# A change to a kernel

A Trainium2 kernel in Tile. Each change is traced through the code before it is run; then its result is given, and at the end why.

## The inputs

From the reference program:

~~~python
D_MODEL = 2048
BATCH = 1
SEQ = 256
DEPTH = 2
HEAD_DIM = 128
MIX_WIDTH = D_MODEL
N_HEADS_A = MIX_WIDTH // (2 * HEAD_DIM)
N_HEADS_B = MIX_WIDTH // (2 * HEAD_DIM)
N_HEADS_C = MIX_WIDTH // HEAD_DIM
N_KV_C = N_HEADS_C // 4
GRID_W = 64
NA_ROW_WIN = 8
NA_COL_WIN = 16
DILATED_BRANCHES = ((128, 1), (512, 4), (2048, 16))
C_RADIUS = 128
BAND_BLOCK = 128
D_FF = 4 * D_MODEL
NORM_EPS = 1e-6
NEG_INF = -1e30
kernel_name = "hybrid_natten_dilated_swa_encoder"
_drawn_inputs = setup_inputs
def setup_inputs(seed: int = 0) -> dict:
    key = jax.random.key(seed)
    ks = jax.random.split(key, 13)
    n_even = (DEPTH + 1) // 2
    n_odd = DEPTH // 2
    d = D_MODEL
    w_even_in = 3 * (N_HEADS_A + N_HEADS_B) * HEAD_DIM
    w_odd_in = (N_HEADS_C + 2 * N_KV_C) * HEAD_DIM
    f32 = jnp.float32
    return {
        'x': jax.random.normal(ks[0], (BATCH, SEQ, d), f32),
        'attn_norm': 1.0 + 0.02 * jax.random.normal(ks[1], (DEPTH, d), f32),
        'mlp_norm': 1.0 + 0.02 * jax.random.normal(ks[2], (DEPTH, d), f32),
        'w_mlp_in': jax.random.normal(ks[3], (DEPTH, d, D_FF), f32) * d ** -0.5,
        'w_mlp_out': jax.random.normal(ks[4], (DEPTH, D_FF, d), f32) * D_FF ** -0.5,
        'even_w_in': jax.random.normal(ks[5], (n_even, d, w_even_in), f32) * d ** -0.5,
        'even_rpb': 0.5 * jax.random.normal(ks[6], (n_even, N_HEADS_A, 2 * NA_ROW_WIN - 1, 2 * NA_COL_WIN - 1), f32),
        'even_w_out': jax.random.normal(ks[7], (n_even, MIX_WIDTH, d), f32) * MIX_WIDTH ** -0.5,
        'odd_w_qkv': jax.random.normal(ks[8], (n_odd, d, w_odd_in), f32) * d ** -0.5,
        'odd_sink': jax.random.normal(ks[9], (n_odd, N_HEADS_C), f32),
        'odd_w_out': jax.random.normal(ks[10], (n_odd, MIX_WIDTH, d), f32) * MIX_WIDTH ** -0.5,
        'final_norm': 1.0 + 0.02 * jax.random.normal(ks[11], (d,), f32),
    }
def setup_inputs(seed=0):
    import zlib
    import numpy as np
    out = dict(_drawn_inputs(seed))
    spreads = {}
    factors = {'attn_norm': 5.169, 'odd_sink': 2.797, 'final_norm': 2.896}
    for name, (base, spread) in spreads.items():
        noise = np.random.default_rng([zlib.crc32(name.encode()), seed]).standard_normal(out[name].shape)
        drawn = base * np.exp(spread * noise) if base else spread * noise
        out[name] = __import__('jax').numpy.asarray(drawn.astype(out[name].dtype))
    for name, factor in factors.items():
        out[name] = (out[name] * factor).astype(out[name].dtype)
    return out
~~~

## The kernel

This version passes the check below.

~~~python
from contextlib import ExitStack
import concourse.bass as bass
import concourse.tile as tile
from concourse import mybir
from concourse.masks import make_identity
from concourse._compat import with_exitstack
F32 = mybir.dt.float32
F32R = mybir.dt.float32r
AF = mybir.ActivationFunctionType
ALU = mybir.AluOpType
AX = mybir.AxisListType
PSUM = bass.MemoryType.PSUM
P = 128
T = 256
D = 2048
KT = D // P
FF = 8192
NH = 16
NKV = 4
GRID = 64
NEG = -1e30
EPS = 1e-6
SCALE = 128.0 ** -0.5
TW = 384
def slopes(n):
    return [2.0 ** (-8.0 * (i + 1) / n) for i in range(n)]
@with_exitstack
def encoder(ctx: ExitStack, tc: tile.TileContext, a: dict, outT: bass.AP):
    nc = tc.nc
    const = ctx.enter_context(tc.tile_pool(name="const", bufs=1))
    raw = ctx.enter_context(tc.tile_pool(name="raw", bufs=3))
    whi = ctx.enter_context(tc.tile_pool(name="whi", bufs=5))
    wlo = ctx.enter_context(tc.tile_pool(name="wlo", bufs=5))
    work = ctx.enter_context(tc.tile_pool(name="work", bufs=3))
    norm = ctx.enter_context(tc.tile_pool(name="norm", bufs=1))
    acc_ps = ctx.enter_context(tc.tile_pool(name="acc_ps", bufs=3, space=PSUM))
    aux_ps = ctx.enter_context(tc.tile_pool(name="aux_ps", bufs=1, space=PSUM))
    xs = const.tile([P, KT, T], F32, name="xs")
    g = const.tile([P, 5, KT], F32, name="g")
    nc.scalar.dma_start(g, a["gains"])
    for i in range(4):
        nc.scalar.dma_start(xs[:, 4 * i:4 * i + 4, :], a["xT"][:, 4 * i:4 * i + 4, :])
    u = const.tile([P, KT, 2, T], F32R, name="u")
    tabs = const.tile([P, 3, TW], F32, name="tabs")
    nc.gpsimd.dma_start(tabs, a["tabs"])
    mask_a = const.tile([P, GRID], F32, name="mask_a")
    nc.gpsimd.dma_start(mask_a, a["mask_a"])
    sink = const.tile([P, NH], F32, name="sink")
    nc.gpsimd.dma_start(sink, a["sink"].partition_broadcast(P))
    ident = const.tile([P, P], F32, name="ident")
    make_identity(nc, ident)
    ones = const.tile([P, P], F32, name="ones")
    nc.vector.memset(ones, 1.0)
    ssq = const.tile([P, T], F32, name="ssq")
    rb = const.tile([P, T], F32, name="rb")
    rb2 = const.tile([P, T], F32, name="rb2")
    def load_unit(src, pieces=2):
        r = raw.tile([P, KT, P], F32, name="r")
        parts = []
        n = KT // pieces
        for i in range(pieces):
            s = slice(i * n, (i + 1) * n)
            if pieces > 2 or i == 0:
                d = s if pieces > 2 else slice(0, KT)
                nc.sync.dma_start(r[:, d, :], src[:, d, :])
            h = whi.tile([P, KT // 2, P], F32R, name="h")
            l = wlo.tile([P, KT // 2, P], F32R, name="l")
            nc.scalar.activation(h[:, :n, :], r[:, s, :], AF.Copy)
            nc.vector.tensor_sub(l[:, :n, :], r[:, s, :], h[:, :n, :].bitcast(F32))
            parts.append((h, l))
        return parts, n
    def unit_matmuls(ps, src, act, first=True, last=True, pieces=2):
        parts, n = load_unit(src, pieces)
        for k in range(KT):
            h, l = parts[k // n]
            nc.tensor.matmul(ps, h[:, k % n, :], act[:, k].rearrange("p a t -> p (a t)"),
                             start=first and k == 0, stop=False)
            nc.tensor.matmul(ps[:, :T], l[:, k % n, :], act[:, k, 0, :],
                             start=False, stop=last and k == KT - 1)
    def joined(ps):
        t = work.tile([P, T], F32, name="t")
        nc.scalar.activation(t, ps[:, T:], AF.Copy)
        z = work.tile([P, T], F32, name="z")
        nc.vector.tensor_add(z, ps[:, :T], t)
        return z
    def split(hi, lo, src):
        nc.scalar.activation(hi, src, AF.Copy)
        nc.vector.tensor_sub(lo, src, hi.bitcast(F32))
    def prepare(k, which, first=False):
        x = xs[:, k, :]
        if which < 4:
            nc.scalar.activation(u[:, k, 0, :], x, AF.Copy, scale=g[:, which, k:k + 1])
            nc.vector.scalar_tensor_tensor(u[:, k, 1, :], x, g[:, which, k:k + 1],
                                           u[:, k, 0, :].bitcast(F32), op0=ALU.mult, op1=ALU.subtract)
        if k == 0:
            nc.scalar.activation(ssq, x, AF.Square)
        else:
            sq = work.tile([P, T], F32, name="sq")
            nc.scalar.activation(sq, x, AF.Square)
            nc.vector.tensor_add(ssq, ssq, sq)
    def finish_norm(squared):
        ps = aux_ps.tile([P, 512], F32, name="m_ps", bufs=2)
        nc.tensor.matmul(ps[:, :T], ones, ssq, start=True, stop=True)
        v = norm.tile([P, T], F32, name="v")
        nc.vector.tensor_scalar(v, ps[:, :T], 1.0 / D, EPS, op0=ALU.mult, op1=ALU.add)
        r0 = norm.tile([P, T], F32, name="r0")
        nc.scalar.activation(r0, v, AF.Ln)
        nc.scalar.activation(r0, r0, AF.Exp, scale=-0.5)
        e = norm.tile([P, T], F32, name="e")
        nc.vector.scalar_tensor_tensor(e, r0, -0.5, r0, op0=ALU.mult, op1=ALU.mult)
        nc.vector.tensor_mul(e, e, v)
        nc.vector.scalar_tensor_tensor(rb, e, 1.5, r0, op0=ALU.add, op1=ALU.mult)
        if squared:
            nc.vector.tensor_mul(rb2, rb, rb)
    def projected(src, scale, pool, name, bufs, pieces=1):
        ps = acc_ps.tile([P, 2 * T], F32, name="acc")
        unit_matmuls(ps, src, u, pieces=pieces)
        z = joined(ps)
        nc.vector.scalar_tensor_tensor(z, z, scale, rb, op0=ALU.mult, op1=ALU.mult)
        return z
    def to_parts(z, pool, name, bufs):
        w = pool.tile([P, 2, T], F32R, name=name, bufs=bufs)
        split(w[:, 0, :], w[:, 1, :], z)
        return w
    def to_rows(z, pool, name, bufs):
        ps = aux_ps.tile([P, 512], F32, name="m_ps", bufs=2)
        for j in range(2):
            nc.tensor.transpose(ps[:, j * P:(j + 1) * P], z[:, j * P:(j + 1) * P], ident)
        w = pool.tile([P, 2, T], F32R, name=name, bufs=bufs)
        split(w[:, 0, :], w[:, 1, :], ps[:, :T])
        return w
    def attend(pool, o, head, q, k, v, biases, sink_col=None):
        s_ps = aux_ps.tile([P, 2, T], F32, name="s_ps", bufs=2)
        for i in range(2):
            qs = slice(i * P, (i + 1) * P)
            for n, (x, y) in enumerate(((0, 0), (0, 1), (1, 0))):
                nc.tensor.matmul(s_ps[:, i, :], q[:, x, qs], k[:, y, :], start=n == 0, stop=n == 2)
        s = pool.tile([P, 2, T], F32, name="s", bufs=2)
        st = pool.tile([P, 8], F32, name="st", bufs=4)
        for i in range(2):
            nc.vector.tensor_tensor_reduce(s[:, i, :], s_ps[:, i, :], biases[i], -1.0, 3e38,
                                           ALU.add, ALU.min, st[:, i:i + 1])
        nm, den = st[:, 0:2], st[:, 2:4]
        if sink_col is not None:
            nc.vector.tensor_scalar(nm, nm, sink_neg[:, head:head + 1], None, op0=ALU.min)
            nc.vector.tensor_scalar(st[:, 4:6], nm, sink_col, None, op0=ALU.add)
            nc.scalar.activation(st[:, 6:8], st[:, 4:6], AF.Exp)
        e = s
        for i in range(2):
            nc.scalar.activation(e[:, i, :], s[:, i, :], AF.Exp, bias=st[:, i:i + 1], scale=-1.0,
                                 accum_out=st[:, 2 + i:3 + i])
        if sink_col is not None:
            nc.vector.tensor_add(den, den, st[:, 6:8])
        rd = pool.tile([P, 2], F32, name="rd", bufs=4)
        nc.vector.reciprocal(rd, den)
        pn = e
        for i in range(2):
            nc.vector.tensor_scalar(pn[:, i, :], e[:, i, :], rd[:, i:i + 1], None, op0=ALU.mult)
        p_ps = aux_ps.tile([P, 2, T], F32, name="p_ps", bufs=1)
        for j in range(2):
            for i in range(2):
                nc.tensor.transpose(p_ps[:, j, i * P:(i + 1) * P], pn[:, i, j * P:(j + 1) * P], ident)
        pt = pool.tile([P, 2, 2, T], F32R, name="pt", bufs=2)
        split(pt[:, 0], pt[:, 1], p_ps)
        o_ps = aux_ps.tile([P, 512], F32, name="m_ps", bufs=2)
        n = 0
        for j in range(2):
            js = slice(j * P, (j + 1) * P)
            for x, y in ((0, 0), (0, 1), (1, 0)):
                nc.tensor.matmul(o_ps[:, :T], v[:, x, js], pt[:, y, j, :], start=n == 0, stop=n == 5)
                n += 1
        split(o[:, head, 0, :], o[:, head, 1, :], o_ps[:, :T])
    def add_to_residual(ps, c, scale=None):
        z = joined(ps)
        if scale is not None:
            nc.vector.tensor_mul(z, z, scale)
        nc.vector.tensor_add(xs[:, c, :], xs[:, c, :], z)
    def project_out(w, o, which):
        for c in range(KT):
            ps = acc_ps.tile([P, 2 * T], F32, name="acc")
            unit_matmuls(ps, w[c], o)
            add_to_residual(ps, c)
            prepare(c, which)
    def toeplitz(pool, slope, which):
        t = pool.tile([P, TW], F32, name="toep", bufs=2)
        nc.vector.scalar_tensor_tensor(t, tabs[:, 0, :], -slope, tabs[:, which, :], op0=ALU.mult, op1=ALU.add)
        return [t[:, P - P * i:P - P * i + T] for i in range(2)]
    def mlp(layer, which_next):
        with tc.tile_pool(name=f"mlp{layer}", bufs=1) as pool:
            for b in range(2):
                hid = pool.tile([P, 2 * KT, 2, T], F32R, name="hid")
                for j in range(2 * KT):
                    ps = acc_ps.tile([P, 2 * T], F32, name="acc")
                    unit_matmuls(ps, a["w_mlp_in"][layer, b * 2 * KT + j], u)
                    z = joined(ps)
                    nc.vector.scalar_tensor_tensor(z, z, 0.0, z, op0=ALU.max, op1=ALU.mult)
                    split(hid[:, j, 0, :], hid[:, j, 1, :], z)
                    if b == 0 and j == 0:
                        finish_norm(True)
                for c in range(KT):
                    ps = acc_ps.tile([P, 2 * T], F32, name="acc")
                    for half in range(2):
                        unit_matmuls(ps, a["w_mlp_out"][layer, b, c, half], hid[:, half * KT:(half + 1) * KT],
                                     first=half == 0, last=half == 1)
                    add_to_residual(ps, c, rb2)
                    if b == 1:
                        prepare(c, which_next)
    for k in range(KT):
        prepare(k, 0)
    with tc.tile_pool(name="attn0", bufs=1) as pool:
        o = pool.tile([P, NH, 2, T], F32R, name="o")
        rel = pool.tile([P, 8, 6, GRID], F32, name="rel")
        for h in range(8):
            rev = pool.tile([P, 6, GRID], F32, name="rev", bufs=2)
            for r in range(2):
                src = bass.AP(tensor=a["rpb"].tensor, offset=a["rpb"].offset + h * 465 + (5 - r) * 31 - 48,
                              ap=[[1, GRID], [31, 6], [1, GRID]])
                nc.gpsimd.dma_start(rev[r * GRID:(r + 1) * GRID], src)
            nc.gpsimd.tensor_tensor(rel[:, h], rev[:, :, ::-1],
                                    mask_a[:, None, :].to_broadcast([P, 6, GRID]), op=ALU.add)
        w = a["even_w_in"]
        sl = slopes(8)
        for h in range(NH):
            base = h if h < 8 else 24 + h - 8
            z = []
            for i, sc in enumerate((SCALE, 1.0, 1.0)):
                ps = acc_ps.tile([P, 2 * T], F32, name="acc")
                unit_matmuls(ps, w[base + 8 * i], u, pieces=4 if h == 0 and i < 2 else 2)
                if h == 0 and i == 0:
                    finish_norm(False)
                zz = joined(ps)
                nc.vector.scalar_tensor_tensor(zz, zz, sc, rb, op0=ALU.mult, op1=ALU.mult)
                if i == 0:
                    q = to_parts(zz, pool, "q", 2)
                elif i == 1:
                    k = to_parts(zz, pool, "k", 2)
                else:
                    v = to_rows(zz, pool, "v", 2)
            if h < 8:
                biases = [rel[:, h, 2 - 2 * i:6 - 2 * i, :].rearrange("p j c -> p (j c)") for i in range(2)]
            else:
                biases = toeplitz(pool, sl[h - 8], 1)
            attend(pool, o, h, q, k, v, biases)
        project_out(a["even_w_out"], o, 1)
    mlp(0, 2)
    with tc.tile_pool(name="attn1", bufs=1) as pool:
        o = pool.tile([P, NH, 2, T], F32R, name="o")
        sink_neg = pool.tile([P, NH], F32, name="sink_neg")
        nc.vector.tensor_scalar(sink_neg, sink, -1.0, None, op0=ALU.mult)
        w = a["odd_w_qkv"]
        sl = slopes(16)
        def head_rows(col, sc):
            ps = acc_ps.tile([P, 2 * T], F32, name="acc")
            unit_matmuls(ps, w[col], u)
            if col == NH:
                finish_norm(False)
            zz = joined(ps)
            nc.vector.scalar_tensor_tensor(zz, zz, sc, rb, op0=ALU.mult, op1=ALU.mult)
            return zz
        for kv in range(NKV):
            k = to_parts(head_rows(NH + kv, 1.0), pool, "k", 2)
            v = to_rows(head_rows(NH + NKV + kv, 1.0), pool, "v", 2)
            for h in range(4 * kv, 4 * kv + 4):
                q = to_parts(head_rows(h, SCALE), pool, "q", 2)
                attend(pool, o, h, q, k, v, toeplitz(pool, sl[h], 2), sink[:, h:h + 1])
        project_out(a["odd_w_out"], o, 3)
    mlp(1, 4)
    finish_norm(False)
    with tc.tile_pool(name="fin", bufs=1) as pool:
        y = pool.tile([P, KT, T], F32, name="y")
        for k in range(KT):
            nc.vector.scalar_tensor_tensor(y[:, k, :], xs[:, k, :], g[:, 4, k:k + 1], rb,
                                           op0=ALU.mult, op1=ALU.mult)
            if k % 4 == 3:
                nc.sync.dma_start(outT[:, k - 3:k + 1, :], y[:, k - 3:k + 1, :])
def _tables(np):
    d = np.abs(np.arange(P)[:, None] - np.arange(TW)[None, :] + P)
    count = (d <= 64).astype(np.int64) + (d % 4 == 0) + (d % 16 == 0)
    tabs = np.zeros((P, 3, TW), np.float32)
    tabs[:, 0] = d
    tabs[:, 1] = np.where(count > 0, np.log(np.maximum(count, 1)), NEG)
    tabs[:, 2] = np.where(d <= 128, 0.0, NEG)
    c = np.arange(P) % GRID
    start = np.clip(c - 8, 0, GRID - 16)
    col = np.arange(GRID)[None, :]
    inside = (col >= start[:, None]) & (col < start[:, None] + 16)
    return tabs, np.where(inside, 0.0, NEG).astype(np.float32)
def _units(np, w):
    k, n = w.shape
    return np.ascontiguousarray(w.reshape(k // P, P, n // P, P).transpose(2, 1, 0, 3))
def kernel(**inputs):
    import numpy as np
    import concourse.bacc as bacc
    from concourse.bass_utils import run_bass_kernel_spmd
    x = {k: np.asarray(v) for k, v in inputs.items()}
    tabs, mask_a = _tables(np)
    gains = np.concatenate([np.stack([x["attn_norm"][i], x["mlp_norm"][i]]) for i in range(2)]
                           + [x["final_norm"][None]])
    host = {
        "xT": x["x"][0].T.reshape(KT, P, T).transpose(1, 0, 2),
        "gains": gains.reshape(5, KT, P).transpose(2, 0, 1),
        "tabs": tabs,
        "mask_a": mask_a,
        "rpb": x["even_rpb"][0][:, :, ::-1],
        "sink": x["odd_sink"][0],
        "even_w_in": _units(np, x["even_w_in"][0]),
        "even_w_out": _units(np, x["even_w_out"][0]),
        "odd_w_qkv": _units(np, x["odd_w_qkv"][0]),
        "odd_w_out": _units(np, x["odd_w_out"][0]),
        "w_mlp_in": np.stack([_units(np, x["w_mlp_in"][i]) for i in range(2)]),
        "w_mlp_out": np.ascontiguousarray(
            x["w_mlp_out"].reshape(2, 2, 2, KT, P, KT, P).transpose(0, 1, 5, 2, 4, 3, 6)),
    }
    nc = bacc.Bacc("TRN2", target_bir_lowering=False, num_devices=1)
    arrays, args = {}, {}
    for name, v in host.items():
        v = np.ascontiguousarray(v)
        arrays[f"in_{name}"] = v
        args[name] = nc.dram_tensor(f"in_{name}", v.shape, mybir.dt.from_np(v.dtype), kind="ExternalInput").ap()
    outT = nc.dram_tensor("outT", (P, KT, T), F32, kind="ExternalOutput").ap()
    with tile.TileContext(nc) as tc:
        encoder(tc, args, outT)
    r = run_bass_kernel_spmd(nc, [arrays], core_ids=[0])
    got = r.results[0]["outT"]
    return np.ascontiguousarray(got.transpose(1, 0, 2).reshape(1, D, T).transpose(0, 2, 1))
~~~

## The check

Each version is built for the chip and then run in the instruction-level simulator with its race detector on. The run must end, and the outputs must be finite and agree with the reference within bounds. A version can fail by a data race, a semaphore race, a deadlock, NaN or inf, wrong values, a read of memory that it has not written, or a refusal by the build. The simulator fills memory that was never written with NaN and refuses most reads of bytes that still belong to an earlier tile. Tile gives a tile its slot at its first write; tiles of one tag take their slots in the order in which the code first writes them, while other ready work may be reordered; a deadlock over slots is found when the kernel is built.

## Change 1, to the kernel above

~~~diff
--- before.py
+++ after.py
@@ -2,7 +2,6 @@
 import concourse.bass as bass
 import concourse.tile as tile
 from concourse import mybir
-from concourse.masks import make_identity
 from concourse._compat import with_exitstack
 F32 = mybir.dt.float32
 F32R = mybir.dt.float32r
@@ -28,251 +27,428 @@
 def encoder(ctx: ExitStack, tc: tile.TileContext, a: dict, outT: bass.AP):
     nc = tc.nc
     const = ctx.enter_context(tc.tile_pool(name="const", bufs=1))
-    raw = ctx.enter_context(tc.tile_pool(name="raw", bufs=3))
+    raw = ctx.enter_context(tc.tile_pool(name="raw", bufs=4))
     whi = ctx.enter_context(tc.tile_pool(name="whi", bufs=5))
     wlo = ctx.enter_context(tc.tile_pool(name="wlo", bufs=5))
     work = ctx.enter_context(tc.tile_pool(name="work", bufs=3))
-    norm = ctx.enter_context(tc.tile_pool(name="norm", bufs=1))
     acc_ps = ctx.enter_context(tc.tile_pool(name="acc_ps", bufs=3, space=PSUM))
     aux_ps = ctx.enter_context(tc.tile_pool(name="aux_ps", bufs=1, space=PSUM))
     xs = const.tile([P, KT, T], F32, name="xs")
+    u = const.tile([P, KT, 2, T], F32R, name="u")
     g = const.tile([P, 5, KT], F32, name="g")
-    nc.scalar.dma_start(g, a["gains"])
-    for i in range(4):
-        nc.scalar.dma_start(xs[:, 4 * i:4 * i + 4, :], a["xT"][:, 4 * i:4 * i + 4, :])
-    u = const.tile([P, KT, 2, T], F32R, name="u")
     tabs = const.tile([P, 3, TW], F32, name="tabs")
-    nc.gpsimd.dma_start(tabs, a["tabs"])
     mask_a = const.tile([P, GRID], F32, name="mask_a")
-    nc.gpsimd.dma_start(mask_a, a["mask_a"])
     sink = const.tile([P, NH], F32, name="sink")
-    nc.gpsimd.dma_start(sink, a["sink"].partition_broadcast(P))
+    sink_neg = const.tile([P, NH], F32, name="sink_neg")
     ident = const.tile([P, P], F32, name="ident")
-    make_identity(nc, ident)
     ones = const.tile([P, P], F32, name="ones")
-    nc.vector.memset(ones, 1.0)
+    eps = const.tile([P, 1], F32, name="eps")
     ssq = const.tile([P, T], F32, name="ssq")
     rb = const.tile([P, T], F32, name="rb")
     rb2 = const.tile([P, T], F32, name="rb2")
-    def load_unit(src, pieces=2):
-        r = raw.tile([P, KT, P], F32, name="r")
+    rcol = const.tile([P, 2], F32, name="rcol")
+    warmed = const.tile([P, 1], F32, name="warmed")
+    nc.scalar.dma_start(g, a["gains"])
+    nc.vector.memset(eps, EPS)
+    nc.vector.memset(ones, 1.0)
+    def warm(func):
+        nc.scalar.activation(warmed, eps, func)
+    warm(AF.Sqrt)
+    AHEAD = 1
+    HALF = KT // 2
+    pending_src = []
+    loaded = []
+    def load_piece(r, src, lo, n):
+        h = whi.tile([P, HALF, P], F32R, name="h")
+        l = wlo.tile([P, HALF, P], F32R, name="l")
+        nc.scalar.activation(h[:, :n, :], r[:, lo:lo + n, :], AF.Copy)
+        nc.vector.tensor_sub(l[:, :n, :], r[:, lo:lo + n, :], h[:, :n, :].bitcast(F32))
+        return h, l
+    def take_unit():
+        while pending_src and len(loaded) <= AHEAD:
+            src = pending_src.pop(0)
+            r = raw.tile([P, KT, P], F32, name="r")
+            nc.sync.dma_start(r, src)
+            loaded.append([load_piece(r, src, i * HALF, HALF) for i in range(2)])
+        return loaded.pop(0)
+    now = [0]
+    tasks = []
+    def later(steps, fn):
+        tasks.append((now[0] + steps, len(tasks), fn))
+        tasks.sort(key=lambda t: t[0])
+    def run_due():
+        while tasks and tasks[0][0] <= now[0]:
+            tasks.pop(0)[2]()
+    def tick():
+        now[0] += 1
+        run_due()
+    def finish_tasks():
+        while tasks:
+            now[0] = max(now[0], tasks[0][0])
+            run_due()
+    def k_range(ps, parts, act, ks, first=True, last=True, summed=False):
+        for k in ks:
+            h, l = parts[k // HALF]
+            start, stop = first and k == 0, last and k == KT - 1
+            if summed:
+                nc.tensor.matmul(ps[:, :T], h[:, k % HALF, :], act[:, k, 0, :], start=start, stop=False)
+                nc.tensor.matmul(ps[:, :T], h[:, k % HALF, :], act[:, k, 1, :], start=False, stop=False)
+            else:
+                nc.tensor.matmul(ps, h[:, k % HALF, :], act[:, k].rearrange("p a t -> p (a t)"),
+                                 start=start, stop=False)
+            nc.tensor.matmul(ps[:, :T], l[:, k % HALF, :], act[:, k, 0, :], start=False, stop=stop)
+            if k % 4 == 3:
+                tick()
+    def unit(done, act, srcs=1, summed=False):
+        ps = acc_ps.tile([P, 2 * T], F32, name="acc")
+        for i in range(srcs):
+            k_range(ps, take_unit(), act[:, i * KT:(i + 1) * KT], range(KT), i == 0, i == srcs - 1, summed)
+        done(ps)
+    def some_units(done, act):
+        ps = [acc_ps.tile([P, 2 * T], F32, name="acc") for _ in done]
         parts = []
-        n = KT // pieces
-        for i in range(pieces):
-            s = slice(i * n, (i + 1) * n)
-            if pieces > 2 or i == 0:
-                d = s if pieces > 2 else slice(0, KT)
-                nc.sync.dma_start(r[:, d, :], src[:, d, :])
-            h = whi.tile([P, KT // 2, P], F32R, name="h")
-            l = wlo.tile([P, KT // 2, P], F32R, name="l")
-            nc.scalar.activation(h[:, :n, :], r[:, s, :], AF.Copy)
-            nc.vector.tensor_sub(l[:, :n, :], r[:, s, :], h[:, :n, :].bitcast(F32))
-            parts.append((h, l))
-        return parts, n
-    def unit_matmuls(ps, src, act, first=True, last=True, pieces=2):
-        parts, n = load_unit(src, pieces)
-        for k in range(KT):
-            h, l = parts[k // n]
-            nc.tensor.matmul(ps, h[:, k % n, :], act[:, k].rearrange("p a t -> p (a t)"),
-                             start=first and k == 0, stop=False)
-            nc.tensor.matmul(ps[:, :T], l[:, k % n, :], act[:, k, 0, :],
-                             start=False, stop=last and k == KT - 1)
+        for i in range(len(done)):
+            parts.append(take_unit())
+            k_range(ps[i], parts[i], act, range(KT - 2))
+        if act is not u:
+            finish_tasks()
+        for i in range(len(done)):
+            k_range(ps[i], parts[i], act, range(KT - 2, KT))
+            done[i](ps[i])
     def joined(ps):
-        t = work.tile([P, T], F32, name="t")
+        t = work.tile([P, T], F32, name="t", bufs=2)
         nc.scalar.activation(t, ps[:, T:], AF.Copy)
-        z = work.tile([P, T], F32, name="z")
+        z = work.tile([P, T], F32, name="z", bufs=4)
         nc.vector.tensor_add(z, ps[:, :T], t)
         return z
     def split(hi, lo, src):
         nc.scalar.activation(hi, src, AF.Copy)
         nc.vector.tensor_sub(lo, src, hi.bitcast(F32))
-    def prepare(k, which, first=False):
-        x = xs[:, k, :]
-        if which < 4:
-            nc.scalar.activation(u[:, k, 0, :], x, AF.Copy, scale=g[:, which, k:k + 1])
-            nc.vector.scalar_tensor_tensor(u[:, k, 1, :], x, g[:, which, k:k + 1],
-                                           u[:, k, 0, :].bitcast(F32), op0=ALU.mult, op1=ALU.subtract)
+    def gained(k, which):
+        x, gk = xs[:, k, :], g[:, which, k:k + 1]
+        if which == 4:
+            nc.scalar.activation(x, x, AF.Copy, scale=gk)
+        else:
+            nc.scalar.activation(u[:, k, 0, :], x, AF.Copy, scale=gk)
+            nc.vector.scalar_tensor_tensor(u[:, k, 1, :], x, gk, u[:, k, 0, :].bitcast(F32),
+                                           op0=ALU.mult, op1=ALU.subtract)
+    def squares(k):
         if k == 0:
-            nc.scalar.activation(ssq, x, AF.Square)
+            nc.scalar.activation(ssq, xs[:, k, :], AF.Square)
         else:
-            sq = work.tile([P, T], F32, name="sq")
-            nc.scalar.activation(sq, x, AF.Square)
+            sq = work.tile([P, T], F32, name="sq", bufs=2)
+            nc.scalar.activation(sq, xs[:, k, :], AF.Square)
             nc.vector.tensor_add(ssq, ssq, sq)
-    def finish_norm(squared):
+    norm = {"ready": False, "waiting": []}
+    def finish_norm(last=None, to=None):
         ps = aux_ps.tile([P, 512], F32, name="m_ps", bufs=2)
-        nc.tensor.matmul(ps[:, :T], ones, ssq, start=True, stop=True)
-        v = norm.tile([P, T], F32, name="v")
-        nc.vector.tensor_scalar(v, ps[:, :T], 1.0 / D, EPS, op0=ALU.mult, op1=ALU.add)
-        r0 = norm.tile([P, T], F32, name="r0")
-        nc.scalar.activation(r0, v, AF.Ln)
-        nc.scalar.activation(r0, r0, AF.Exp, scale=-0.5)
-        e = norm.tile([P, T], F32, name="e")
+        parts = [ssq] if last is None else [ssq, last]
+        for j in range(2):
+            for n, part in enumerate(parts):
+                nc.tensor.matmul(ps[:, j:j + 1], part[:, j * P:(j + 1) * P], ones[:, 0:1],
+                                 start=n == 0, stop=n == len(parts) - 1)
+        r0, v, e = (work.tile([P, 2], F32, name=n, bufs=1) for n in ("r0", "v", "e"))
+        nc.scalar.activation(r0, ps[:, :2], AF.Sqrt, bias=eps, scale=1.0 / D)
+        nc.vector.tensor_scalar(v, ps[:, :2], 1.0 / D, EPS, op0=ALU.mult, op1=ALU.add)
+        nc.vector.reciprocal(r0, r0)
         nc.vector.scalar_tensor_tensor(e, r0, -0.5, r0, op0=ALU.mult, op1=ALU.mult)
         nc.vector.tensor_mul(e, e, v)
-        nc.vector.scalar_tensor_tensor(rb, e, 1.5, r0, op0=ALU.add, op1=ALU.mult)
-        if squared:
-            nc.vector.tensor_mul(rb2, rb, rb)
-    def projected(src, scale, pool, name, bufs, pieces=1):
-        ps = acc_ps.tile([P, 2 * T], F32, name="acc")
-        unit_matmuls(ps, src, u, pieces=pieces)
-        z = joined(ps)
-        nc.vector.scalar_tensor_tensor(z, z, scale, rb, op0=ALU.mult, op1=ALU.mult)
-        return z
-    def to_parts(z, pool, name, bufs):
-        w = pool.tile([P, 2, T], F32R, name=name, bufs=bufs)
-        split(w[:, 0, :], w[:, 1, :], z)
-        return w
-    def to_rows(z, pool, name, bufs):
-        ps = aux_ps.tile([P, 512], F32, name="m_ps", bufs=2)
+        nc.vector.scalar_tensor_tensor(rcol, e, 1.5, r0, op0=ALU.add, op1=ALU.mult)
+        diag = work.tile([P, 2, P], F32, name="diag", bufs=1)
         for j in range(2):
-            nc.tensor.transpose(ps[:, j * P:(j + 1) * P], z[:, j * P:(j + 1) * P], ident)
-        w = pool.tile([P, 2, T], F32R, name=name, bufs=bufs)
-        split(w[:, 0, :], w[:, 1, :], ps[:, :T])
-        return w
-    def attend(pool, o, head, q, k, v, biases, sink_col=None):
-        s_ps = aux_ps.tile([P, 2, T], F32, name="s_ps", bufs=2)
-        for i in range(2):
-            qs = slice(i * P, (i + 1) * P)
-            for n, (x, y) in enumerate(((0, 0), (0, 1), (1, 0))):
-                nc.tensor.matmul(s_ps[:, i, :], q[:, x, qs], k[:, y, :], start=n == 0, stop=n == 2)
-        s = pool.tile([P, 2, T], F32, name="s", bufs=2)
-        st = pool.tile([P, 8], F32, name="st", bufs=4)
-        for i in range(2):
-            nc.vector.tensor_tensor_reduce(s[:, i, :], s_ps[:, i, :], biases[i], -1.0, 3e38,
-                                           ALU.add, ALU.min, st[:, i:i + 1])
-        nm, den = st[:, 0:2], st[:, 2:4]
-        if sink_col is not None:
-            nc.vector.tensor_scalar(nm, nm, sink_neg[:, head:head + 1], None, op0=ALU.min)
-            nc.vector.tensor_scalar(st[:, 4:6], nm, sink_col, None, op0=ALU.add)
-            nc.scalar.activation(st[:, 6:8], st[:, 4:6], AF.Exp)
-        e = s
-        for i in range(2):
-            nc.scalar.activation(e[:, i, :], s[:, i, :], AF.Exp, bias=st[:, i:i + 1], scale=-1.0,
-                                 accum_out=st[:, 2 + i:3 + i])
-        if sink_col is not None:
-            nc.vector.tensor_add(den, den, st[:, 6:8])
-        rd = pool.tile([P, 2], F32, name="rd", bufs=4)
-        nc.vector.reciprocal(rd, den)
-        pn = e
-        for i in range(2):
-            nc.vector.tensor_scalar(pn[:, i, :], e[:, i, :], rd[:, i:i + 1], None, op0=ALU.mult)
-        p_ps = aux_ps.tile([P, 2, T], F32, name="p_ps", bufs=1)
+            nc.vector.tensor_scalar(diag[:, j, :], ident, rcol[:, j:j + 1], None, op0=ALU.mult)
+        def along():
+            out = aux_ps.tile([P, 512], F32, name="m_ps", bufs=2)
+            nc.tensor.matmul(out[:, :T], ones, diag.rearrange("p j t -> p (j t)"), start=True, stop=True)
+            to(out[:, :T])
+        return along
+    def norm_for_heads():
+        def to(r):
+            nc.vector.tensor_copy(rb, r)
+            norm["ready"] = True
+            while norm["waiting"]:
+                norm["waiting"].pop(0)()
+        later(2, finish_norm(to=to))
+        warm(AF.Exp)
+    def norm_for_mlp():
+        def to(r):
+            nc.scalar.activation(rb2, r, AF.Square)
+        later(2, finish_norm(to=to))
+        norm["ready"] = False
+    def head_parts(pool, name, bufs, scale, keep):
+        def done(ps):
+            z = joined(ps)
+            def rest():
+                nc.vector.scalar_tensor_tensor(z, z, scale, rb, op0=ALU.mult, op1=ALU.mult)
+                w = pool.tile([P, 2, T], F32R, name=name, bufs=bufs)
+                split(w[:, 0, :], w[:, 1, :], z)
+                keep.append(w)
+            if norm["ready"]:
+                rest()
+            else:
+                norm["waiting"].append(rest)
+        return done
+    def value_pair(pool, keep):
+        ps = acc_ps.tile([P, 2, T], F32, name="acc")
+        for half in range(2):
+            parts = take_unit()
+            for kk in range(HALF):
+                k = half * HALF + kk
+                h, l = (w.rearrange("p k c -> p (k c)")[:, (kk % 4) * T:(kk % 4 + 1) * T] for w in parts[kk // 4])
+                for j in range(2):
+                    js = slice(j * P, (j + 1) * P)
+                    for n, (x, y) in enumerate(((0, h), (0, l), (1, h))):
+                        nc.tensor.matmul(ps[:, j, :], u[:, k, x, js], y,
+                                         start=k == 0 and j == 0 and n == 0,
+                                         stop=k == KT - 1 and n == 2, skip_group_check=True)
+                if kk % 2 == 1:
+                    tick()
+        assert norm["ready"]
+        w = pool.tile([P, 2, 2, T], F32R, name="v", bufs=1)
         for j in range(2):
+            nc.scalar.activation(w[:, 0, j, :], ps[:, j, :], AF.Copy, scale=rcol[:, j:j + 1])
+            nc.vector.scalar_tensor_tensor(w[:, 1, j, :], ps[:, j, :], rcol[:, j:j + 1],
+                                           w[:, 0, j, :].bitcast(F32), op0=ALU.mult, op1=ALU.subtract)
+        keep.append(w)
+    def attend(pool, o, head, q, k, v, side, biases, sunk=False):
+        def scores():
+            if not q or not k:
+                later(1, scores)
+                return
+            qh, kh, bias = q[0], k[0], biases()
+            s_ps = aux_ps.tile([P, 2, T], F32, name="s_ps", bufs=2)
             for i in range(2):
-                nc.tensor.transpose(p_ps[:, j, i * P:(i + 1) * P], pn[:, i, j * P:(j + 1) * P], ident)
-        pt = pool.tile([P, 2, 2, T], F32R, name="pt", bufs=2)
-        split(pt[:, 0], pt[:, 1], p_ps)
-        o_ps = aux_ps.tile([P, 512], F32, name="m_ps", bufs=2)
-        n = 0
-        for j in range(2):
-            js = slice(j * P, (j + 1) * P)
-            for x, y in ((0, 0), (0, 1), (1, 0)):
-                nc.tensor.matmul(o_ps[:, :T], v[:, x, js], pt[:, y, j, :], start=n == 0, stop=n == 5)
-                n += 1
-        split(o[:, head, 0, :], o[:, head, 1, :], o_ps[:, :T])
-    def add_to_residual(ps, c, scale=None):
-        z = joined(ps)
-        if scale is not None:
-            nc.vector.tensor_mul(z, z, scale)
-        nc.vector.tensor_add(xs[:, c, :], xs[:, c, :], z)
-    def project_out(w, o, which):
-        for c in range(KT):
-            ps = acc_ps.tile([P, 2 * T], F32, name="acc")
-            unit_matmuls(ps, w[c], o)
-            add_to_residual(ps, c)
-            prepare(c, which)
+                qs = slice(i * P, (i + 1) * P)
+                for n, (x, y) in enumerate(((0, 0), (0, 1), (1, 0))):
+                    nc.tensor.matmul(s_ps[:, i, :], qh[:, x, qs], kh[:, y, :], start=n == 0, stop=n == 2)
+            s = pool.tile([P, 2, T], F32, name="s", bufs=2)
+            st = pool.tile([P, 8], F32, name="st", bufs=4)
+            rd = pool.tile([P, 2], F32, name="rd", bufs=4)
+            for i in range(2):
+                nc.vector.tensor_tensor_reduce(s[:, i, :], s_ps[:, i, :], bias[i], -1.0, 3e38,
+                                               ALU.add, ALU.min, st[:, i:i + 1])
+            nm, den = st[:, 0:2], st[:, 2:4]
+            if sunk:
+                nc.vector.tensor_scalar(nm, nm, sink_neg[:, head:head + 1], None, op0=ALU.min)
+            for i in range(2):
+                nc.scalar.activation(s[:, i, :], s[:, i, :], AF.Exp, bias=st[:, i:i + 1], scale=-1.0,
+                                     accum_out=st[:, 2 + i:3 + i])
+            if sunk:
+                nc.scalar.activation(st[:, 6:8], nm, AF.Exp, bias=sink[:, head:head + 1])
+                nc.vector.tensor_add(den, den, st[:, 6:8])
+            nc.vector.reciprocal(rd, den)
+            for i in range(2):
+                nc.vector.tensor_scalar(s[:, i, :], s[:, i, :], rd[:, i:i + 1], None, op0=ALU.mult)
+            later(LAG_P, lambda: weights(s))
+        def weights(s):
+            p_ps = aux_ps.tile([P, 2, T], F32, name="p_ps", bufs=1)
+            for j in range(2):
+                for i in range(2):
+                    nc.tensor.transpose(p_ps[:, j, i * P:(i + 1) * P], s[:, i, j * P:(j + 1) * P], ident)
+            pt = pool.tile([P, 2, 2, T], F32R, name="pt", bufs=2)
+            split(pt[:, 0], pt[:, 1], p_ps)
+            state["pt"] = pt
+            state["at"] = now[0]
+            try_values()
+        def try_values():
+            if not v:
+                later(1, try_values)
+            else:
+                later(LAG_O, values)
+        def values():
+            pt, vv = state["pt"], v[0]
+            o_ps = aux_ps.tile([P, 512], F32, name="m_ps", bufs=2)
+            n = 0
+            for j in range(2):
+                for x, y in ((0, 0), (0, 1), (1, 0)):
+                    nc.tensor.matmul(o_ps[:, :T], vv[:, x, j, side * P:(side + 1) * P], pt[:, y, j, :],
+                                     start=n == 0, stop=n == 5)
+                    n += 1
+            split(o[:, head, 0, :], o[:, head, 1, :], o_ps[:, :T])
+        state = {}
+        later(LAG_S, scores)
+    LAG_S, LAG_P, LAG_O = 3, 4, 3
+    def project_out(o, which):
+        def done(c):
+            def fn(ps):
+                z = joined(ps)
+                nc.vector.tensor_add(xs[:, c, :], xs[:, c, :], z)
+                gained(c, which)
+                squares(c)
+            return fn
+        some_units([done(c) for c in range(3)], o)
+        warm(AF.Sqrt)
+        for c in range(3, KT):
+            unit(done(c), o)
     def toeplitz(pool, slope, which):
-        t = pool.tile([P, TW], F32, name="toep", bufs=2)
-        nc.vector.scalar_tensor_tensor(t, tabs[:, 0, :], -slope, tabs[:, which, :], op0=ALU.mult, op1=ALU.add)
-        return [t[:, P - P * i:P - P * i + T] for i in range(2)]
+        def fn():
+            t = pool.tile([P, TW], F32, name="toep", bufs=2)
+            nc.vector.scalar_tensor_tensor(t, tabs[:, 0, :], -slope, tabs[:, which, :],
+                                           op0=ALU.mult, op1=ALU.add)
+            return [t[:, P - P * i:P - P * i + T] for i in range(2)]
+        return fn
     def mlp(layer, which_next):
         with tc.tile_pool(name=f"mlp{layer}", bufs=1) as pool:
             for b in range(2):
                 hid = pool.tile([P, 2 * KT, 2, T], F32R, name="hid")
-                for j in range(2 * KT):
-                    ps = acc_ps.tile([P, 2 * T], F32, name="acc")
-                    unit_matmuls(ps, a["w_mlp_in"][layer, b * 2 * KT + j], u)
-                    z = joined(ps)
-                    nc.vector.scalar_tensor_tensor(z, z, 0.0, z, op0=ALU.max, op1=ALU.mult)
-                    split(hid[:, j, 0, :], hid[:, j, 1, :], z)
-                    if b == 0 and j == 0:
-                        finish_norm(True)
+                def hidden(j):
+                    def fn(ps):
+                        z = joined(ps)
+                        nc.vector.scalar_tensor_tensor(z, z, 0.0, z, op0=ALU.max, op1=ALU.mult)
+                        split(hid[:, j, 0, :], hid[:, j, 1, :], z)
+                    return fn
+                def added(c, final):
+                    def fn(ps):
+                        z = ps[:, :T] if final else joined(ps)
+                        y = work.tile([P, T], F32, name="y", bufs=1)
+                        nc.vector.tensor_mul(y, z, rb2)
+                        nc.vector.tensor_add(xs[:, c, :], xs[:, c, :], y)
+                        if b == 1:
+                            if final:
+                                gained_last()
+                            elif which_next == 4:
+                                squares(c)
+                                gained(c, which_next)
+                            else:
+                                gained(c, which_next)
+                                squares(c)
+                    return fn
+                if b == 0:
+                    some_units([hidden(0), hidden(1)], u)
+                    later(2, norm_for_mlp)
+                for j in range(2 if b == 0 else 0, 2 * KT):
+                    unit(hidden(j), u)
                 for c in range(KT):
-                    ps = acc_ps.tile([P, 2 * T], F32, name="acc")
-                    for half in range(2):
-                        unit_matmuls(ps, a["w_mlp_out"][layer, b, c, half], hid[:, half * KT:(half + 1) * KT],
-                                     first=half == 0, last=half == 1)
-                    add_to_residual(ps, c, rb2)
-                    if b == 1:
-                        prepare(c, which_next)
-    for k in range(KT):
-        prepare(k, 0)
+                    final = which_next == 4 and b == 1 and c == KT - 1
+                    unit(added(c, final), hid, srcs=2, summed=final)
+    w0, w1 = a["even_w_in"], a["odd_w_qkv"]
+    for p in range(8):
+        base = 2 * p if p < 4 else 24 + 2 * (p - 4)
+        for i in range(2):
+            pending_src.extend([w0[base + i], w0[base + 8 + i]])
+        pending_src.extend([a["even_w_v"][p, i] for i in range(2)])
+    pending_src.extend([a["even_w_out"][c] for c in range(KT)])
+    def mlp_units(layer):
+        for b in range(2):
+            pending_src.extend([a["w_mlp_in"][layer, b * 2 * KT + j] for j in range(2 * KT)])
+            pending_src.extend([a["w_mlp_out"][layer, b, c, i] for c in range(KT) for i in range(2)])
+    mlp_units(0)
+    for p in range(2):
+        pending_src.extend([w1[NH + 2 * p + i] for i in range(2)])
+        pending_src.extend([a["odd_w_v"][p, i] for i in range(2)])
+        pending_src.extend([w1[8 * p + i] for i in range(8)])
+    pending_src.extend([a["odd_w_out"][c] for c in range(KT)])
+    mlp_units(1)
+    STARTERS = 3
+    GROUPS = ((0, 2), (2, 4), (4, 8), (8, 12), (12, 16))
+    starters = [pending_src.pop(0) for _ in range(STARTERS)]
+    sps = [acc_ps.tile([P, 2 * T], F32, name="acc") for _ in range(STARTERS)]
+    rs = [raw.tile([P, KT, P], F32, name="r") for _ in range(STARTERS)]
+    for k0, k1 in GROUPS:
+        nc.sync.dma_start(xs[:, k0:k1, :], a["xT"][:, k0:k1, :])
+        for r, src in zip(rs, starters):
+            nc.sync.dma_start(r[:, k0:k1, :], src[:, k0:k1, :])
+    nc.sync.dma_start(ident, a["ident"])
+    nc.sync.dma_start(mask_a, a["mask_a"])
+    hl = [None] * STARTERS
+    for k0, k1 in GROUPS:
+        ks = slice(k0 % HALF, (k1 - 1) % HALF + 1)
+        if k0 % HALF == 0:
+            hl = [(whi.tile([P, HALF, P], F32R, name="h"), wlo.tile([P, HALF, P], F32R, name="l"))
+                  for _ in range(STARTERS)]
+        for i in range(STARTERS):
+            split(hl[i][0][:, ks, :], hl[i][1][:, ks, :], rs[i][:, k0:k1, :])
+            if i == 0:
+                for k in range(k0, k1):
+                    gained(k, 0)
+        for i in range(STARTERS):
+            h, l = hl[i]
+            for k in range(k0, k1):
+                nc.tensor.matmul(sps[i], h[:, k % HALF, :], u[:, k].rearrange("p a t -> p (a t)"),
+                                 start=k == 0, stop=False)
+                nc.tensor.matmul(sps[i][:, :T], l[:, k % HALF, :], u[:, k, 0, :], start=False, stop=k == KT - 1)
+    def some_squares(gi):
+        def fn():
+            for k in range(4 * gi, 4 * gi + 4):
+                squares(k)
+        return fn
+    for gi in range(4):
+        later(1 + gi, some_squares(gi))
+    later(8, norm_for_heads)
     with tc.tile_pool(name="attn0", bufs=1) as pool:
         o = pool.tile([P, NH, 2, T], F32R, name="o")
-        rel = pool.tile([P, 8, 6, GRID], F32, name="rel")
-        for h in range(8):
-            rev = pool.tile([P, 6, GRID], F32, name="rev", bufs=2)
+        sl = slopes(8)
+        def grid_bias(h):
+            def fn():
+                rel = rels[h]
+                return [rel[:, 2 - 2 * i:6 - 2 * i, :].rearrange("p j c -> p (j c)") for i in range(2)]
+            return fn
+        rels = []
+        def make_grid_bias(h):
+            rev = pool.tile([P, 6, GRID], F32, name="rev", bufs=1)
             for r in range(2):
                 src = bass.AP(tensor=a["rpb"].tensor, offset=a["rpb"].offset + h * 465 + (5 - r) * 31 - 48,
                               ap=[[1, GRID], [31, 6], [1, GRID]])
-                nc.gpsimd.dma_start(rev[r * GRID:(r + 1) * GRID], src)
-            nc.gpsimd.tensor_tensor(rel[:, h], rev[:, :, ::-1],
-                                    mask_a[:, None, :].to_broadcast([P, 6, GRID]), op=ALU.add)
-        w = a["even_w_in"]
-        sl = slopes(8)
-        for h in range(NH):
-            base = h if h < 8 else 24 + h - 8
-            z = []
-            for i, sc in enumerate((SCALE, 1.0, 1.0)):
-                ps = acc_ps.tile([P, 2 * T], F32, name="acc")
-                unit_matmuls(ps, w[base + 8 * i], u, pieces=4 if h == 0 and i < 2 else 2)
-                if h == 0 and i == 0:
-                    finish_norm(False)
-                zz = joined(ps)
-                nc.vector.scalar_tensor_tensor(zz, zz, sc, rb, op0=ALU.mult, op1=ALU.mult)
-                if i == 0:
-                    q = to_parts(zz, pool, "q", 2)
-                elif i == 1:
-                    k = to_parts(zz, pool, "k", 2)
-                else:
-                    v = to_rows(zz, pool, "v", 2)
-            if h < 8:
-                biases = [rel[:, h, 2 - 2 * i:6 - 2 * i, :].rearrange("p j c -> p (j c)") for i in range(2)]
-            else:
-                biases = toeplitz(pool, sl[h - 8], 1)
-            attend(pool, o, h, q, k, v, biases)
-        project_out(a["even_w_out"], o, 1)
+                nc.sync.dma_start(rev[r * GRID:(r + 1) * GRID], src)
+            rel = pool.tile([P, 6, GRID], F32, name="rel", bufs=4)
+            nc.gpsimd.tensor_tensor(rel, rev[:, :, ::-1], mask_a[:, None, :].to_broadcast([P, 6, GRID]),
+                                    op=ALU.add)
+            rels.append(rel)
+        for h in range(2):
+            make_grid_bias(h)
+        nc.sync.dma_start(tabs, a["tabs"])
+        nc.sync.dma_start(sink, a["sink"].partition_broadcast(P))
+        nc.gpsimd.tensor_scalar(sink_neg, sink, -1.0, None, op0=ALU.mult)
+        for p in range(8):
+            q, k, v = [[], []], [[], []], []
+            for i in range(2):
+                for j, (dst, name, sc) in enumerate(((q, "q", SCALE), (k, "k", 1.0))):
+                    done = head_parts(pool, name, 2, sc, dst[i])
+                    if p == 0 and 2 * i + j < STARTERS:
+                        done(sps[2 * i + j])
+                    else:
+                        unit(done, u)
+                h = 2 * p + i
+                attend(pool, o, h, q[i], k[i], v, i,
+                       grid_bias(h) if h < 8 else toeplitz(pool, sl[h - 8], 1))
+            if p < 3:
+                for h in range(2 * p + 2, 2 * p + 4):
+                    make_grid_bias(h)
+            value_pair(pool, v)
+        project_out(o, 1)
+        finish_tasks()
     mlp(0, 2)
     with tc.tile_pool(name="attn1", bufs=1) as pool:
         o = pool.tile([P, NH, 2, T], F32R, name="o")
-        sink_neg = pool.tile([P, NH], F32, name="sink_neg")
-        nc.vector.tensor_scalar(sink_neg, sink, -1.0, None, op0=ALU.mult)
-        w = a["odd_w_qkv"]
         sl = slopes(16)
-        def head_rows(col, sc):
-            ps = acc_ps.tile([P, 2 * T], F32, name="acc")
-            unit_matmuls(ps, w[col], u)
-            if col == NH:
-                finish_norm(False)
-            zz = joined(ps)
-            nc.vector.scalar_tensor_tensor(zz, zz, sc, rb, op0=ALU.mult, op1=ALU.mult)
-            return zz
-        for kv in range(NKV):
-            k = to_parts(head_rows(NH + kv, 1.0), pool, "k", 2)
-            v = to_rows(head_rows(NH + NKV + kv, 1.0), pool, "v", 2)
-            for h in range(4 * kv, 4 * kv + 4):
-                q = to_parts(head_rows(h, SCALE), pool, "q", 2)
-                attend(pool, o, h, q, k, v, toeplitz(pool, sl[h], 2), sink[:, h:h + 1])
-        project_out(a["odd_w_out"], o, 3)
+        for p in range(2):
+            k, v = [[], []], []
+            done = [head_parts(pool, "k", 2, 1.0, k[i]) for i in range(2)]
+            if p == 0:
+                some_units(done, u)
+                later(2, norm_for_heads)
+            else:
+                for i in range(2):
+                    unit(done[i], u)
+            value_pair(pool, v)
+            for i in range(8):
+                h = 8 * p + i
+                q = []
+                unit(head_parts(pool, "q", 2, SCALE, q), u)
+                attend(pool, o, h, q, k[i // 4], v, i // 4, toeplitz(pool, sl[h], 2), True)
+        project_out(o, 3)
+        finish_tasks()
+    last_sq = work.tile([P, T], F32, name="last_sq", bufs=1)
+    def gained_last():
+        nc.scalar.activation(last_sq, xs[:, KT - 1, :], AF.Square)
+        gained(KT - 1, 4)
     mlp(1, 4)
-    finish_norm(False)
-    with tc.tile_pool(name="fin", bufs=1) as pool:
-        y = pool.tile([P, KT, T], F32, name="y")
-        for k in range(KT):
-            nc.vector.scalar_tensor_tensor(y[:, k, :], xs[:, k, :], g[:, 4, k:k + 1], rb,
-                                           op0=ALU.mult, op1=ALU.mult)
-            if k % 4 == 3:
-                nc.sync.dma_start(outT[:, k - 3:k + 1, :], y[:, k - 3:k + 1, :])
+    def to(r):
+        for k0, k1 in ((0, 1), (1, 2)) + tuple((k, k + 2) for k in range(2, KT, 2)):
+            ks = slice(k0, k1)
+            nc.vector.tensor_mul(xs[:, ks, :], xs[:, ks, :], r[:, None, :].to_broadcast([P, k1 - k0, T]))
+            nc.sync.dma_start(outT[:, ks, :], xs[:, ks, :])
+    finish_norm(last_sq, to)()
 def _tables(np):
     d = np.abs(np.arange(P)[:, None] - np.arange(TW)[None, :] + P)
     count = (d <= 64).astype(np.int64) + (d % 4 == 0) + (d % 16 == 0)
@@ -288,6 +464,10 @@
 def _units(np, w):
     k, n = w.shape
     return np.ascontiguousarray(w.reshape(k // P, P, n // P, P).transpose(2, 1, 0, 3))
+def _value_units(np, w):
+    k, n = w.shape
+    return np.ascontiguousarray(
+        w.reshape(2, KT // 2, P, n // T, T).transpose(3, 0, 2, 1, 4).reshape(n // T, 2, P, KT, P))
 def kernel(**inputs):
     import numpy as np
     import concourse.bacc as bacc
@@ -301,9 +481,12 @@
         "gains": gains.reshape(5, KT, P).transpose(2, 0, 1),
         "tabs": tabs,
         "mask_a": mask_a,
+        "ident": np.eye(P, dtype=np.float32),
         "rpb": x["even_rpb"][0][:, :, ::-1],
         "sink": x["odd_sink"][0],
         "even_w_in": _units(np, x["even_w_in"][0]),
+        "even_w_v": np.concatenate([_value_units(np, x["even_w_in"][0][:, c:c + 1024]) for c in (2048, 5120)]),
+        "odd_w_v": _value_units(np, x["odd_w_qkv"][0][:, 2560:]),
         "even_w_out": _units(np, x["even_w_out"][0]),
         "odd_w_qkv": _units(np, x["odd_w_qkv"][0]),
         "odd_w_out": _units(np, x["odd_w_out"][0]),
~~~

### Trace

1. The diff in order, a line each.
   - `raw` goes to 4 buffers. Pool `norm` and `make_identity` leave; `sink_neg`, `eps`, `rcol`, `warmed` enter `const`, and `ident` comes by DMA.
   - `take_unit` keeps one unit ahead out of `pending_src`; `later`/`tick`/`finish_tasks` defer emission.
   - `some_units` holds back k=14,15 of two or three units. `work` tags become t 2, z 4, sq 2, r0/v/e/diag/y/last_sq 1.
   - `finish_norm` gets token-column sums, `rcol`, `diag` and a broadcast matmul. `value_pair` makes V rows with u stationary.
   - `attend` splits into scores, weights and values. Three starter units run in k groups.
   - `rel` is per head (4 slots), `rev` has 1 slot, `v` 1 slot.
   - The last residual column uses `summed` and `last_sq`; output is scaled in place in `xs`. The host adds `even_w_v`, `odd_w_v`, `ident`.

2. Space, in bytes per partition. const: 16384 + 32768 + 320 + 4608 + 256 + 64 + 64 + 512 + 512 + 3072 + three padded to 32 (96) = 58656. raw 32768, whi and wlo 40960. work: 2048 + 4096 + 2048 + 96 + 1024 + 1024 + 1024 = 11360. Base 143744. attn0: o 32768, rev 1536, rel 6144, q/k/v/s 16384, st and rd 256, pt 8192, toep 3072 = 68352. Total 212096, against about 208 KiB. The old kernel's attn0 total was 136320 + 76032 = 212352, larger. The mlp phase takes 209280. PSUM: 3 + 2 + 2 + 1 = 8 banks. All fits.

3. Are weights taken in the order queued? Starters pop q0, k0, q1; the first `unit` takes k1, then two value units. For p≥4, base 24+2(p-4) and +8 match the B heads. attn1 queues two k, two v, eight q, and takes them so. The mlp order is 32 in, then (c, i) out, per b. The orders agree.

4. Value layout. `reshape(2, 8, 128, n//256, 256).transpose(3,0,2,1,4)` gives per partition kk*256+c. A piece of 8×128 holds four kk, so `parts[kk // 4]` with `(kk % 4) * T` is right. Columns 2048 and 5120 are blocks 16 and 40; odd V starts at 20*128 = 2560.

5. `value_pair` starts only at k=0, j=0, n=0. Does j=1 accumulate stale data? The Trainium skill's PSUM page says a starting matmul clears the bits of the whole bank in the quadrants written, so j=1's first matmul overwrites. Could it be issued ahead of the start? Both need the same h piece and ready u, and the start comes first in the code with no extra requirement. Closed.

6. First trips through the timetable. Starters make no ticks. k1's unit brings now to 4, and squares run at 1 to 4. `value_pair` runs 4→12; at 8 `norm_for_heads` emits `finish_norm`; at 10 `along` writes `rb` and releases four waiting `rest` calls. Four z tiles wait on four slots, and nothing else asks for z earlier. `assert norm["ready"]` holds at 12, and `rcol` is already written. Scores of heads 0 and 1 follow at 10, weights at 14, values at 17. No read of `rb` precedes its writer.

7. Middle trip, p=1: 12→36. Head 2: scores 23, weights 27, values poll until `v` is appended after 36, then 37+3 = 40. Head 3 likewise 40. The next pt is written at 51, the next v at 60. rel for heads 4, 5 reuses the slots of 0, 1, whose scores were emitted at 10. No slot cycle appears.

8. Does `project_out` read o rows nobody has written? attn0: p=7 ends at 180; heads 12 and 13 had values at 160; 14 and 15 come at 184 or in `finish_tasks`, before k=14,15. attn1, relative to its start: p=0 ends at 48, k at 56, v at 64, head 8+i attends at 68+4i. Head 13: attends 88, scores 91, weights 95, values 98. Project_out starts at 96 and ticks at k=3 (97), k=7 (98), k=11 (99); o[:,13] is written at k=7's tick, before k=12,13. Head 12 is at 94. Heads 14 (102) and 15 (106) precede the held-back pair. Tight, yet every write comes first.

9. Do 5 slots of h deadlock in `some_units` of three? At the third take, live are 0b, 1b, 2a, 2b and 3a; 3b lacks a slot. It needs 2a's release, which needs unit 2's k=0..7 on TensorE. Those read 2a and o[0..7] and write the third acc bank, freed by earlier reads of it; none depends on 3b. The wait ends. Starters ask for 6 h tiles, but the first three are last read in group (4,8), before the sixth is written. raw's fifth tile waits only for a starter's splits. For two units the peak is exactly 5.

10. `finish_norm`: two single-column groups in one bank, j=0 closed before j=1 starts; clearing bits keeps data. Even with `last_sq` each pair is consecutive. `r0` is 1/sqrt, one Newton step gives `rcol`. ones^T times diag puts rcol[t,j] in every row. VectorE reads of PSUM have one PSUM input each: `tensor_mul(xs, xs, r)`, `tensor_mul(y, z, rb2)`, the V residual. Legal.

11. Norm sums: for `which_next == 4`, `squares(c)` precedes the in-place `gained`; column 15 goes to `last_sq` and is added by the second matmul, so all 16 columns count once. `norm["ready"]` is False from layer 0's mlp until attn1's +12, inside its value pair (+8 to +16). `rb2` is written in ticks of the early hidden units, long before `added(0)`. `gained_last` is bound before mlp(1).

12. Sink: `exp(nm + sink)` with nm already min'ed with `sink_neg`, written by GpSimd from the DMA'd `sink`. Starter ranges give ks 0:2, 2:4, 4:8, 0:4, 4:8, covering every h row before its matmul. `finish_tasks` closes each attention pool with no task left. mask_a is queued before the rev DMAs.

13. Weighing: no fault is found. The riskiest access is `o[:, 13]` in attn1's `project_out`, closed by `if k % 4 == 3: tick()` at k=7. The remaining doubt is the near-full SBUF, smaller than before, and untried call forms such as `rearrange` on a whole tile. The forecast is a pass.

Verdict before the run: it passes the check (chance of passing: 84 in 100).

### Result

The version passed the check.

## Why change 1 passed

A near version read memory that it had not written, or went out of bounds:

~~~text
RuntimeError: Attempt to read data for sbuf tensor o_10551 (id: 1490) accessed memory that's potentially conflicting with
  - hid_7396 (line 291, id: 1042)
~~~

From that version to this one:

~~~diff
--- before.py
+++ after.py
@@ -111,4 +111,6 @@
             parts.append(take_unit())
             k_range(ps[i], parts[i], act, range(KT - 2))
+        if act is not u:
+            finish_tasks()
         for i in range(len(done)):
             k_range(ps[i], parts[i], act, range(KT - 2, KT))
~~~

The thin place is head 15 of `attn1`. Counting ticks from the start of `attn1`, its q unit ends at 96, so `attend` schedules scores at 99, weights at 103 and values at 106. `project_out(o, 3)` also starts at 96. The first loop of `some_units` runs `range(KT - 2)` for three units, three ticks each, and ends at 105. The `split` into `o[:, 15]` is therefore still undone, and the next matmuls read k=14 and then k=15, with a tick only after k=15.

`if act is not u:` / `finish_tasks()` advances `now` and writes head 15 first. Head 14 was already written at 102.

The near version lacks exactly those two lines. Its message names `o_10551` conflicting with `hid_7396`: `o` was read where the bytes still belong to the earlier MLP tile. The message does not name the head; by the count it is likely `o[:, 15]` of `attn1`. The `o` of `attn0` is safe even without the lines, since its last values come at 184 and the loop there runs from 180 to 189.

The deciding rule comes from the check text and the message: most reads of a tile's bytes are refused unless those bytes were written before them in code order. Tile orders accesses it has seen, and it cannot order a read behind a write not yet emitted.

On a chip. No chip run of this version is shown, and a pass in the simulator leaves that open.

The trace in hindsight. The forecast was right. Step 8 decided it: its times 98, 102 and 106 for heads 13, 14 and 15 recount correctly, and it placed heads 14 and 15 before the held-back pair. It did not say that 106 lies past the loop's end at 105, nor name `finish_tasks()` as the line that covers it in `attn1`.

Step 13 is false in "The riskiest access is `o[:, 13]`". That head is emitted at 98 and first read after the tick to 99. Head 15 is one tick late without the call.

Step 5's order of the two j groups leaned partly on an assumption about the scheduler. The pass settles the SBUF fit, the slot waits and the `rearrange` forms.

To carry over. When writes are deferred by a tick counter, compare the due time of the last writer with the counter at its first reader in every caller, and name the flush call that closes any gap.
